# Start-up of layer 0: loading of the memory key/value weights and the first tensor-engine work

A Trainium2 kernel in raw Bass, reviewed for correctness before it was run.

## The reference

~~~python
import jax, jax.numpy as jnp
from jax import lax
import numpy as np
D_MODEL = 1024
BATCH = 1
SEQ = 256
DEPTH = 2
GRID_W = 64
N_MEM = 256
HEAD_DIM = 64
NORM_EPS = 1e-6
MEM_HEADS = 4
MEM_DIM = MEM_HEADS * HEAD_DIM
MIX_DIM = D_MODEL - MEM_DIM
NA_HEADS = MIX_DIM // HEAD_DIM
NA_WIN_H = 8
NA_WIN_W = 16
NA_QBLK_W = 16
NA_KBLK_W = NA_QBLK_W + NA_WIN_W
NA_IN = 3 * MIX_DIM + MEM_DIM
GLA_HEADS = 4
GLA_DK = MIX_DIM // 2 // GLA_HEADS
GLA_DV = MIX_DIM // GLA_HEADS
GLA_GATE_RANK = 16
GLA_TAU = 16.0
GLA_CHUNK = 64
GLA_IN = 2 * GLA_HEADS * GLA_DK + 2 * MIX_DIM + 2 * GLA_GATE_RANK + MEM_DIM
N_GROUPS = 4
EXPERTS_PER_GROUP = 8
N_EXPERTS = N_GROUPS * EXPERTS_PER_GROUP
TOP_K = 2
EXPERT_FF = 512
MOE_BLOCK = 256
N_NA_LAYERS = (DEPTH + 1) // 2
N_GLA_LAYERS = DEPTH // 2
kernel_name = "hybrid_na_gla_hmoe_encoder"
def rms_norm(x, g):
    xf = x.astype(jnp.float32)
    y = xf * lax.rsqrt(jnp.mean(xf * xf, axis=-1, keepdims=True) + NORM_EPS)
    return (y * g.astype(jnp.float32)).astype(x.dtype)
def neighbourhood_attention(q, k, v, rpb):
    B, T, H, Dh = q.shape
    rows = T // GRID_W
    kh = min(NA_WIN_H, rows)
    ncb = GRID_W // NA_QBLK_W
    n_keys = kh * NA_KBLK_W
    scale = HEAD_DIM ** -0.5
    qcol = np.arange(GRID_W).reshape(ncb, NA_QBLK_W)
    kcol = (np.clip(np.arange(ncb) * NA_QBLK_W - NA_WIN_W // 2, 0, GRID_W - NA_KBLK_W)[:, None]
            + np.arange(NA_KBLK_W))
    cstart = np.clip(qcol - NA_WIN_W // 2, 0, GRID_W - NA_WIN_W)
    col_in = ((kcol[:, None, :] >= cstart[:, :, None])
              & (kcol[:, None, :] < cstart[:, :, None] + NA_WIN_W))
    dcol = np.clip(kcol[:, None, :] - qcol[:, :, None], 1 - NA_WIN_W, NA_WIN_W - 1) + NA_WIN_W - 1
    rstart = np.clip(np.arange(rows) - kh // 2, 0, rows - kh)
    drow = rstart[:, None] + np.arange(kh)[None, :] - np.arange(rows)[:, None] + NA_WIN_H - 1
    bias = rpb.astype(jnp.float32)[:, drow[:, :, None, None, None], dcol[None, None]]
    bias = jnp.where(col_in[None, None, None], bias, -jnp.inf)
    bias = bias.transpose(1, 0, 3, 4, 2, 5).reshape(rows, H, ncb, NA_QBLK_W, n_keys)
    kg = k.reshape(B, rows, GRID_W, H, Dh)
    vg = v.reshape(B, rows, GRID_W, H, Dh)
    qg = q.reshape(B, rows, GRID_W, H, Dh).transpose(1, 0, 2, 3, 4)
    def row_block(args):
        r0, q_row, b_row = args
        def gather(a):
            a = lax.dynamic_slice_in_dim(a, r0, kh, axis=1)[:, :, kcol]
            return a.transpose(0, 2, 1, 3, 4, 5).reshape(B, ncb, n_keys, H, Dh)
        k_blk, v_blk = gather(kg), gather(vg)
        q_blk = q_row.reshape(B, ncb, NA_QBLK_W, H, Dh)
        s = jnp.einsum('bjqhd,bjnhd->bhjqn', q_blk, k_blk,
                       preferred_element_type=jnp.float32) * scale + b_row
        p = jax.nn.softmax(s, axis=-1).astype(v.dtype)
        o = jnp.einsum('bhjqn,bjnhd->bjqhd', p, v_blk)
        return o.reshape(B, GRID_W, H, Dh)
    out = lax.map(row_block, (jnp.asarray(rstart, jnp.int32), qg, bias))
    return out.transpose(1, 0, 2, 3, 4).reshape(B, T, H * Dh)
def gla_chunked(q, k, v, log_a):
    B, T, H, dk = q.shape
    dv = v.shape[-1]
    c = GLA_CHUNK
    n = T // c
    chunk = lambda a: a.reshape(B, n, c, H, a.shape[-1]).transpose(0, 1, 3, 2, 4)
    q, k, v, log_a = chunk(q), chunk(k), chunk(v), chunk(log_a)
    b = jnp.cumsum(log_a, axis=3)
    b_mid = b[:, :, :, c // 2 - 1:c // 2]
    b_last = b[:, :, :, -1:]
    a = jnp.einsum('bnhid,bnhjd->bnhij', q * jnp.exp(b - b_mid), k * jnp.exp(b_mid - b))
    a = jnp.where(jnp.tril(jnp.ones((c, c), dtype=bool)), a, 0.0)
    o_intra = jnp.einsum('bnhij,bnhjv->bnhiv', a, v)
    q_st = jnp.moveaxis(q * jnp.exp(b), 1, 0)
    k_st = jnp.moveaxis(k * jnp.exp(b_last - b), 1, 0)
    v_st = jnp.moveaxis(v, 1, 0)
    dec = jnp.moveaxis(jnp.exp(b_last[:, :, :, 0]), 1, 0)
    def step(S, xs):
        qs, ks, vs, d = xs
        o = jnp.einsum('bhid,bhdv->bhiv', qs, S)
        S = S * d[..., None] + jnp.einsum('bhjd,bhjv->bhdv', ks, vs)
        return S, o
    S0 = jnp.zeros((B, H, dk, dv), jnp.float32)
    _, o_inter = lax.scan(step, S0, (q_st, k_st, v_st, dec))
    o = o_intra + jnp.moveaxis(o_inter, 0, 1)
    return o.transpose(0, 1, 3, 2, 4).reshape(B, T, H, dv)
def gla_mixer(u, gate_up, gate_bias, out_norm):
    B, T, _ = u.shape
    kd = GLA_HEADS * GLA_DK
    q, k, v, g, r_f, r_b, mq = jnp.split(
        u, np.cumsum([kd, kd, MIX_DIM, MIX_DIM, GLA_GATE_RANK, GLA_GATE_RANK]), axis=-1)
    heads = lambda a, d: a.astype(jnp.float32).reshape(B, T, GLA_HEADS, d)
    q = heads(q, GLA_DK) * (GLA_DK ** -0.5)
    k = heads(k, GLA_DK)
    v = heads(v, GLA_DV)
    def log_decay(r, d):
        z = (r @ gate_up[d]).astype(jnp.float32) + gate_bias[d].astype(jnp.float32)
        return heads(jax.nn.log_sigmoid(z) / GLA_TAU, GLA_DK)
    flip = lambda a: a[:, ::-1]
    o_fwd = gla_chunked(q, k, v, log_decay(r_f, 0))
    o_bwd = flip(gla_chunked(flip(q), flip(k), flip(v), flip(log_decay(r_b, 1))))
    o = rms_norm(o_fwd + o_bwd, out_norm).astype(u.dtype).reshape(B, T, MIX_DIM)
    return o * jax.nn.silu(g), mq
def memory_attention(mq, mkv):
    B, T, _ = mq.shape
    q = mq.reshape(B, T, MEM_HEADS, HEAD_DIM)
    k, v = jnp.split(mkv, 2, axis=-1)
    k = k.reshape(B, -1, MEM_HEADS, HEAD_DIM)
    v = v.reshape(B, -1, MEM_HEADS, HEAD_DIM)
    s = jnp.einsum('bthd,bmhd->bhtm', q, k, preferred_element_type=jnp.float32) * (HEAD_DIM ** -0.5)
    p = jax.nn.softmax(s, axis=-1).astype(v.dtype)
    return jnp.einsum('bhtm,bmhd->bthd', p, v).reshape(B, T, MEM_DIM)
def hierarchical_moe(x, w_group, b_group, w_router, b_router, w1, w3, w2):
    B, T, D = x.shape
    xt = x.reshape(-1, D)
    n_tok = xt.shape[0]
    g_prob = jax.nn.softmax((xt @ w_group).astype(jnp.float32) + b_group.astype(jnp.float32), axis=-1)
    g_gate, g_idx = lax.top_k(g_prob, 1)
    e_logits = ((xt @ w_router).astype(jnp.float32) + b_router.astype(jnp.float32)
                ).reshape(n_tok, N_GROUPS, EXPERTS_PER_GROUP)
    e_logits = jnp.take_along_axis(e_logits, g_idx[:, :, None], axis=1)[:, 0]
    top_l, top_i = lax.top_k(e_logits, TOP_K)
    gate = jax.nn.softmax(top_l, axis=-1) * g_gate
    expert = g_idx * EXPERTS_PER_GROUP + top_i
    n_asg = n_tok * TOP_K
    a_exp = expert.reshape(-1)
    a_tok = jnp.repeat(jnp.arange(n_tok, dtype=jnp.int32), TOP_K)
    a_w = gate.reshape(-1)
    order = jnp.argsort(a_exp)
    s_exp = a_exp[order]
    counts = jnp.zeros((N_EXPERTS,), jnp.int32).at[a_exp].add(1)
    padded = (counts + MOE_BLOCK - 1) // MOE_BLOCK * MOE_BLOCK
    start = jnp.cumsum(counts) - counts
    pend = jnp.cumsum(padded)
    pstart = pend - padded
    dest = pstart[s_exp] + jnp.arange(n_asg, dtype=jnp.int32) - start[s_exp]
    n_blocks = -(-n_asg // MOE_BLOCK) + N_EXPERTS
    n_rows = n_blocks * MOE_BLOCK
    row_tok = jnp.full((n_rows,), n_tok, jnp.int32).at[dest].set(a_tok[order])
    row_w = jnp.zeros((n_rows,), x.dtype).at[dest].set(a_w[order].astype(x.dtype))
    block_start = jnp.arange(n_blocks, dtype=jnp.int32) * MOE_BLOCK
    block_exp = jnp.minimum(jnp.sum(block_start[:, None] >= pend[None, :], axis=1), N_EXPERTS - 1)
    x_pad = jnp.concatenate([xt, jnp.zeros((1, D), xt.dtype)], axis=0)
    xb = x_pad[row_tok].reshape(n_blocks, MOE_BLOCK, D)
    def expert_block(args):
        xi, e = args
        return (jax.nn.silu(xi @ w1[e]) * (xi @ w3[e])) @ w2[e]
    yb = lax.map(expert_block, (xb, block_exp)).reshape(n_rows, D)
    y = jnp.zeros((n_tok + 1, D), x.dtype).at[row_tok].add(yb * row_w[:, None])[:n_tok]
    return y.reshape(B, T, D)
def setup_inputs(seed: int = 0) -> dict:
    key = jax.random.key(seed)
    ks = jax.random.split(key, 21)
    nrm = lambda k, shape, s: jax.random.normal(k, shape, jnp.float32) * s
    D = D_MODEL
    return {
        "x": nrm(ks[0], (BATCH, SEQ, D), 1.0),
        "mem": nrm(ks[1], (BATCH, N_MEM, D), 1.0),
        "mem_norm": 1.0 + nrm(ks[2], (D,), 0.02),
        "final_norm": 1.0 + nrm(ks[3], (D,), 0.02),
        "norm_mix": 1.0 + nrm(ks[4], (DEPTH, D), 0.02),
        "norm_ffn": 1.0 + nrm(ks[5], (DEPTH, D), 0.02),
        "w_mem_kv": nrm(ks[6], (DEPTH, D, 2 * MEM_DIM), D ** -0.5),
        "w_out": nrm(ks[7], (DEPTH, D, D), D ** -0.5),
        "na_w_in": nrm(ks[8], (N_NA_LAYERS, D, NA_IN), D ** -0.5),
        "na_rpb": nrm(ks[9], (N_NA_LAYERS, NA_HEADS, 2 * NA_WIN_H - 1, 2 * NA_WIN_W - 1), 0.1),
        "gla_w_in": nrm(ks[10], (N_GLA_LAYERS, D, GLA_IN), D ** -0.5),
        "gla_gate_up": nrm(ks[11], (N_GLA_LAYERS, 2, GLA_GATE_RANK, GLA_HEADS * GLA_DK), GLA_GATE_RANK ** -0.5),
        "gla_gate_bias": nrm(ks[12], (N_GLA_LAYERS, 2, GLA_HEADS * GLA_DK), 0.1),
        "gla_out_norm": 1.0 + nrm(ks[13], (N_GLA_LAYERS, GLA_DV), 0.02),
        "moe_w_group": nrm(ks[14], (DEPTH, D, N_GROUPS), D ** -0.5),
        "moe_b_group": nrm(ks[15], (DEPTH, N_GROUPS), 0.01),
        "moe_w_router": nrm(ks[16], (DEPTH, D, N_EXPERTS), D ** -0.5),
        "moe_b_router": nrm(ks[17], (DEPTH, N_EXPERTS), 0.01),
        "moe_w1": nrm(ks[18], (DEPTH, N_EXPERTS, D, EXPERT_FF), D ** -0.5),
        "moe_w3": nrm(ks[19], (DEPTH, N_EXPERTS, D, EXPERT_FF), D ** -0.5),
        "moe_w2": nrm(ks[20], (DEPTH, N_EXPERTS, EXPERT_FF, D), EXPERT_FF ** -0.5),
    }
def reference(x, mem, mem_norm, final_norm, norm_mix, norm_ffn, w_mem_kv, w_out,
              na_w_in, na_rpb, gla_w_in, gla_gate_up, gla_gate_bias, gla_out_norm,
              moe_w_group, moe_b_group, moe_w_router, moe_b_router, moe_w1, moe_w3, moe_w2):
    B, T, _ = x.shape
    mem_n = rms_norm(mem, mem_norm)
    for i in range(DEPTH):
        h = rms_norm(x, norm_mix[i])
        mkv = mem_n @ w_mem_kv[i]
        j = i // 2
        if i % 2 == 0:
            u = h @ na_w_in[j]
            q, k, v, mq = jnp.split(u, [MIX_DIM, 2 * MIX_DIM, 3 * MIX_DIM], axis=-1)
            hd = lambda a: a.reshape(B, T, NA_HEADS, HEAD_DIM)
            mix = neighbourhood_attention(hd(q), hd(k), hd(v), na_rpb[j])
        else:
            mix, mq = gla_mixer(h @ gla_w_in[j], gla_gate_up[j], gla_gate_bias[j], gla_out_norm[j])
        att = memory_attention(mq, mkv)
        x = x + jnp.concatenate([mix, att], axis=-1) @ w_out[i]
        x = x + hierarchical_moe(rms_norm(x, norm_ffn[i]), moe_w_group[i], moe_b_group[i],
                                 moe_w_router[i], moe_b_router[i], moe_w1[i], moe_w3[i], moe_w2[i])
    return rms_norm(x, final_norm)
_drawn_inputs = setup_inputs
def setup_inputs(seed=0):
    import zlib
    import numpy as np
    out = dict(_drawn_inputs(seed))
    spreads = {}
    factors = {'mem_norm': 8.0,
     'final_norm': 27.043,
     'moe_b_group': 29.672,
     'na_rpb': 4.206,
     'gla_gate_up': 4.6,
     'gla_gate_bias': 8.0,
     'gla_out_norm': 31.44,
     'moe_b_router': 8.0,
     'norm_ffn': 2.672}
    for name, (base, spread) in spreads.items():
        noise = np.random.default_rng([zlib.crc32(name.encode()), seed]).standard_normal(out[name].shape)
        drawn = base * np.exp(spread * noise) if base else spread * noise
        out[name] = __import__('jax').numpy.asarray(drawn.astype(out[name].dtype))
    for name, factor in factors.items():
        out[name] = (out[name] * factor).astype(out[name].dtype)
    return out
~~~

## The kernel before

This version passed the check below.

Parts that the change does not touch are left out, as marked.

~~~python
from contextlib import ExitStack
import concourse.bass as bass
from concourse import mybir
F32 = mybir.dt.float32
I32 = mybir.dt.int32
ALU = mybir.AluOpType
ACT = mybir.ActivationFunctionType
AX_X = mybir.AxisListType.X
P = 128
D = 1024
T = 256
TT = T // P
KC = D // P
EPS = 1e-6
GRID = 64
DH = 64
MIX = 768
NPAIR = 6
MPAIR = 2
RPB_H, RPB_W = 15, 31
NA_DR = 6
HG, DK, DV, CH = 4, 96, 192, 64
NCH = T // CH
NG, EG = 4, 8
NE = NG * EG
FF = 512
E4 = 4
CAP = 32
NQ = NE // E4
SELS = 2 * NQ + 2
FILLS = 12
SLOT = 4096
RSLOTS = 6
SLOTS = 8
PAIRS = NQ // 2
LAPS = 2 * FILLS // SLOTS
BIG = 1e30
C_ID, C_ONE, C_TRI, C_IOTA, C_IOTAM, C_THR, C_NAM, C_MF, C_MB = 0, 128, 256, 384, 416, 448, 456, 520, 584
C_END = 648
NBANK = {0: (0, 2), 1: (4, 6), 2: (4, 6), 3: (0, 2), 4: (6, 0)}
KVB, WOB, OB, KSTB, RTB = (0, 2), ((0, 2), (4, 2)), (2, 0), (0, 1, 7, 6), (0, 4)
i_xs = {0: 0, 1: 1, 3: 2}
N1 = NPAIR + MPAIR
SMALL = 16 * 16
# ... lines 45 to 63 left out
def build(nc, x, mem, mem_norm, final_norm, norm_mix, norm_ffn, w_mem_kv, w_out, na_w_in, na_rpb, gla_w_in,
          gla_gate_up, gla_gate_bias, gla_out_norm, moe_w_group, moe_b_group, moe_w_router, moe_b_router,
          moe_w1, moe_w3, moe_w2, consts, out):
    with ExitStack() as ctx:
        def sb(name, shape, dt=F32):
            return ctx.enter_context(nc.sbuf_tensor(name, shape, dt))
        def sem(name):
            return ctx.enter_context(nc.semaphore(name))
# ... lines 72 to 90 left out
        ARENA = 15360
        arena = sb("arena", [P, ARENA])
        def cut(off, *dims, parts=P):
            n = 1
            for v in dims:
                n *= v
            assert off + n <= ARENA
            v = arena[0:parts, off:off + n]
            if len(dims) == 1:
                return v
            names = "abcde"[:len(dims)]
            return v.rearrange(f"p ({' '.join(names)}) -> p {' '.join(names)}",
                               **{names[i]: dims[i] for i in range(1, len(dims))})
        ps = ctx.enter_context(nc.psum_tensor("ps", [P, 8, 512], F32))
        ident = cst[:, C_ID:C_ID + P]
        ones = cst[:, C_ONE:C_ONE + P]
        tri = cst[:, C_TRI:C_TRI + P]
        iota = cst[:, C_IOTA:C_IOTA + 32]
        iotam = cst[:, C_IOTAM:C_IOTAM + 32]
        rpbt = cut(0, 2 * NPAIR, NA_DR, GRID)
        v0 = cut(4608, TT, MIX)
        qk = cut(6144, 2, 2, T)
        mqT0 = cut(7168, MPAIR, T)
        prob0 = cut(7680, 2, TT, T)
        pT0 = xs[:, 0, :].rearrange("p (h a k) -> p h a k", h=2, a=TT)
        memT = cut(ARENA - 2048, KC, T)
        v1 = cut(0, TT, MIX)
        g1 = cut(1536, TT, MIX)
        qT = cut(3072, HG, T, parts=DK)
        kT = cut(4096, HG, T, parts=DK)
        bcum = cut(5120, 2, HG * T, parts=DK)
        qi = cut(7168, 2, HG * T, parts=DK)
        ki = cut(9216, 2, HG * T, parts=DK)
        qs = cut(11264, 2, HG * T, parts=DK)
        ks = cut(13312, 2, HG * T, parts=DK)
        mqT1 = mixT[:, 6:8, :]
        prob1 = mixT[:, 0:4, :].rearrange("p (h a) k -> p h a k", h=2)
        pT1 = cut(3072, 2, TT, T)
        ksT = xs[:, :, :].rearrange("p a d -> p (a d)")[:, 0:2 * TT * HG * DK].rearrange(
            "p (d a h c) -> p d a h c", d=2, a=TT, h=HG)
        rT = xs[0:32, :, :].rearrange("p a d -> p (a d)")[:, 1792:2048]
        amask = cut(3072, 2, HG, TT, CH)
        asum = cut(4096, HG, TT, CH)
        state = cut(5120, 2, 3, HG, DV, parts=DK)
        sig1 = cut(13312, TT, MIX)
        ppos = cut(0, TT, NE + E4)
        wtok = cut(80, TT, NE + E4)
        sel = cut(160, TT, E4, CAP)
        selw = cut(416, TT, E4, CAP)
        selwT = cut(672, TT, P)
        xsel = cut(928, KC, P)
        sg = cut(1952, FF)
        act = cut(2464, FF)
        actT = cut(2976, FF // P, P)
        yb = cut(3488, D)
        lg = cut(4512, TT, NG + NE)
        t4a = cut(4600, TT, NG)
        goh = cut(4608, TT, NG)
        gpen = cut(4616, TT, NG)
        me = cut(4624, TT, NE)
        oh1 = cut(4688, TT, NE)
        oh2 = cut(4752, TT, NE)
        t32a = cut(4816, TT, NE)
        t32b = cut(4880, TT, NE)
        msk = cut(4944, TT, NE)
        sc = cut(5008, 16, TT)
        cmp8 = cut(5040, 8)
        ntmp = cut(5048, 2)
        mixT_as_tokens = mixT[:, :, :].rearrange("p c t -> p (c t)").rearrange("p (a d) -> p a d", a=TT)
        fin = hT[:, :, :].rearrange("p c t -> p (c t)").rearrange("p (a d) -> p a d", a=TT)
        fnorm = mixT[:, 0:4, :].rearrange("p c t -> p (c t)")
        arena_slots = cut(5120, SLOTS - RSLOTS, SLOT)
        sqj = hT[:, :, :].rearrange("p c t -> p (c t)")
        def norm_src(i):
            return mixT_as_tokens if i == 0 else xres
        s_x, s_mem, s_cst, s_rpb, s_small = sem("x_in"), sem("mem_in"), sem("const_in"), sem("rpb_in"), sem("small_in")
        s_gain = sem("gains_in")
        s_gup0 = sem("gup_zeroed")
        s_scrap = sem("scrap_written")
        s_fn = sem("final_norm_in")
        s_out = sem("out_written")
        ring_in = [sem(f"ring_in{i}") for i in range(SLOTS)]
        ring_used = sem("ring_used")
        dchain = sem("dve_chain")
        sp_spare = sem("sp_spare")
        fin_ready = sem("final_ready")
        next_round = sem("next_round")
        n_sq = sem("squares")
        n_var = sem("variance")
        n_sd = sem("deviation")
        n_xs = sem("scaled")
        n_tr = sem("transposed")
        n_hT = sem("normed")
        kv_mm = [sem(f"memkv_mm{i}") for i in range(2)]
        kv_cp = [sem(f"memkv_cp{i}") for i in range(2)]
        v_mm = [sem(f"v_mm{i}") for i in range(2)]
        v_cp = [sem(f"v_cp{i}") for i in range(2)]
        mq_cp = [sem(f"mq_cp{i}") for i in range(2)]
        qk_mm, qk_cp = sem("qk_mm"), sem("qk_cp")
        at_sc = sem("scores")
        at_mx = sem("negmax")
        at_ex = sem("exps")
        at_p = sem("probs")
        at_tr = sem("probsT_mm")
        at_pT = sem("probsT")
        at_o = sem("pv_mm")
        at_oT = sem("mixT")
        s_mask = sem("rpb_masked")
        res = [sem(f"mixed{i}") for i in range(2)]
        wo_mm = sem("wout_tile0")
        mq_mm = sem("mq_mm")
        r_mm, r_cp, z_mm, z_sb = sem("rank_mm"), sem("rank_cp"), sem("z_mm"), sem("z_biased")
        gq_mm, gq_cp = sem("gla_qk_mm"), sem("gla_qk_cp")
        g_mm, g_cp, g_ex = sem("g_mm"), sem("g_cp"), sem("g_sigmoid")
        l_na, l_ex, l_ln = sem("neg_abs"), sem("ls_exp"), sem("ls_ln")
        d_b, d_mid, d_last = sem("b_cum"), sem("b_minus_mid"), sem("last_minus_b")
        e_done = sem("decay_exps")
        q_in, k_in, q_st, k_st = sem("q_intra"), sem("k_intra"), sem("q_state"), sem("k_state")
        kst_mm, kst_cp = sem("k_stateT_mm"), sem("k_stateT")
        a_mm, a_cp = sem("a_mm"), sem("a_masked")
        u_mm, u_st = sem("u_mm"), sem("state_ready")
        o_mm, o_sq, o_var, o_sd, o_mix = sem("o_mm"), sem("o_squares"), sem("o_variance"), sem("o_dev"), sem("o_mix")
        m_tr, m_cp = sem("mix_tr"), sem("mix_cp")
        resets = sem("scan_resets")
        rt_mm = [sem(f"logits{i}") for i in range(2)]
        rt_d = [sem(f"exp_in{i}") for i in range(2)]
        rt_e = [sem(f"exp_out{i}") for i in range(2)]
        rt_m = [sem(f"routed{i}") for i in range(2)]
        rt_p = [sem(f"positions{i}") for i in range(2)]
        rt_n = [sem(f"rounds{i}") for i in range(2)]
        moe_done = [sem(f"moe_done{i}") for i in range(2)]
        class Quads:
            def __init__(self, tag):
                self.sel_ready = sem(f"sel_ready_{tag}")
                self.selT_mm = sem(f"selT_mm_{tag}")
                self.gathered = sem(f"gathered_{tag}")
                self.xsel_ready = sem(f"xsel_ready_{tag}")
                self.selwT_ready = sem(f"selwT_ready_{tag}")
                self.exp_done = sem(f"exp_done_{tag}")
                self.silu = sem(f"silu_{tag}")
                self.act_ready = sem(f"act_ready_{tag}")
                self.actT_mm = sem(f"actT_mm_{tag}")
                self.actT_ready = sem(f"actT_ready_{tag}")
                self.yb_ready = sem(f"yb_ready_{tag}")
                self.scattered = sem(f"scattered_{tag}")
                self.added = sem(f"added_{tag}")
        PRE0 = 10
        B1 = PRE0 + NQ * FILLS + 1
        PRE1 = B1 + 10
        def rows(w, c0, c1):
            return w.rearrange("(p k) n -> p k n", k=KC)[:, :, c0:c1]
        def slot_view(slot):
            return ring[:, slot * SLOT:(slot + 1) * SLOT] if slot < RSLOTS else arena_slots[:, slot - RSLOTS, :]
        def region(slot, off, n, k):
            a = ring[:, slot * SLOT + off:slot * SLOT + off + n * k]
            return a.rearrange("p (k n) -> p k n", k=k)
        win0, win1 = na_w_in[0], gla_w_in[0]
        KV_FILL = FILLS
        kvw = [region(0, 0, 512, KC),
               slot_view((PRE0 + KV_FILL) % SLOTS).rearrange("p (k n) -> p k n", k=KC)]
        vw0 = region(1, 0, MIX, KC)
        mqw0 = region(1, MIX * KC, 256, KC)
        qkw = [[region(3 + p // 2, (p % 2) * 2048 + t * 1024, P, KC) for t in range(2)] for p in range(NPAIR)]
        wow = [[region(s, 0, D, 4) for s in (0, 1)], [region(s, 0, D, 4) for s in (3, 4)]]
        rw1 = region(3, 0, 288, KC)
        qkw1 = [[region(4, (3 * t + j) * P * KC, P, KC) for j in range(3)] for t in range(2)]
        vgw1 = region(0, 0, 2 * MIX, KC)
        wo_src = [[w_out[l][512 * i:512 * i + 512, :].rearrange("(c p) n -> p c n", p=P) for i in range(2)]
                  for l in range(2)]
        stream0 = [(0, 0, kvw[0], rows(w_mem_kv[0], 0, 512)),
                   (1, 0, vw0, rows(win0, 2 * MIX, 3 * MIX)),
                   (2, 0, mqw0, rows(win0, 3 * MIX, 3 * MIX + 256))]
        for p in range(NPAIR):
            for t in range(2):
                stream0.append((3 + p // 2, 0, qkw[p][t], rows(win0, t * MIX + p * P, t * MIX + p * P + P)))
        stream0 += [(0, 1, wow[0][0], wo_src[0][0]), (1, 3, wow[0][1], wo_src[0][1])]
        stream1 = [(3, B1 - 7, rw1, rows(win1, 3 * MIX, 3 * MIX + 288)),
                   *[(5, B1 - 5, qkw1[t][j][:, :, c0:c0 + n], rows(win1, t * HG * DK + w0, t * HG * DK + w0 + n))
                     for t in range(2) for j in range(3) for c0, w0, n in ((0, j * DK, DK), (DK, 3 * DK + 32 * j, 32))],
                   (2, B1, vgw1, rows(win1, MIX, 3 * MIX)),
                   (3, B1 + 1, wow[1][0], wo_src[1][0]),
                   (4, B1 + 3, wow[1][1], wo_src[1][1])]
        count = [0] * SLOTS
        arrive0, arrive1 = [], []
        for slot, _, _, _ in stream0:
            count[slot] += 16
            arrive0.append((ring_in[slot], count[slot]))
        base0 = list(count)
        for n in range(NQ * FILLS + 1):
            count[(PRE0 + n) % SLOTS] += 16
        for slot, _, _, _ in stream1:
            count[slot] += 16
            arrive1.append((ring_in[slot], count[slot]))
        base1 = list(count)
        first, more = Quads("first"), Quads("more")
        class Run:
            def __init__(self, sig, slot0, ring_in, ring_used, in_base, used_base):
                self.sig, self.slot0, self.ring_in, self.ring_used = sig, slot0, ring_in, ring_used
                self.in_base, self.used_base = in_base, used_base
            def fill(self, pair, n):
                slot = (self.slot0 + n) % SLOTS
                return slot, pair * (LAPS * 16) + ((n // SLOTS + 1) * 16 + self.in_base[slot])
            def used(self, pair, n):
                return pair * (2 * FILLS) + (self.used_base + n)
        main = [Run(first, PRE0 % SLOTS, ring_in, ring_used, base0, PRE0),
                Run(first, 5, ring_in, ring_used, base1, PRE1)]
        more_in, more_used = [sem(f"more_in{i}") for i in range(SLOTS)], sem("more_used")
        extra = Run(more, 0, more_in, more_used, [0] * SLOTS, SLOTS)
        w1v = [moe_w1[l].rearrange("e (p k) f -> p e (k f)", k=KC) for l in range(2)]
        w3v = [moe_w3[l].rearrange("e (p k) f -> p e (k f)", k=KC) for l in range(2)]
        w2v = [moe_w2[l].rearrange("e (j p) n -> j p e n", p=P) for l in range(2)]
        def rounds(eng, l):
            hi = eng.value_load(nround[0:1, l:l + 1], min_val=0, max_val=(l + 1) * (T // CAP - 1))
            return (eng.value_load(nround[0:1, 0:1], min_val=0, max_val=T // CAP - 1) if l else 0), hi
        def small_loads():
            loads = [(gnorm[:], gla_out_norm[0:1, :].to_broadcast([P, DV])),
                     (gcol[:, 3, :], norm_mix[1].rearrange("(p k) -> p k", k=KC))]
            for l in range(2):
                loads += [(gcol[:, 2 + 2 * l, :], norm_ffn[l].rearrange("(p k) -> p k", k=KC)),
                          (wlog[:, l, :, 0:NG], moe_w_group[l].rearrange("(p k) n -> p k n", k=KC)),
                          (wlog[:, l, :, NG:NG + NE], moe_w_router[l].rearrange("(p k) n -> p k n", k=KC)),
                          (rbias[:, l, 0:NG], moe_b_group[l:l + 1, :].to_broadcast([P, NG])),
                          (rbias[:, l, NG:NG + NE], moe_b_router[l:l + 1, :].to_broadcast([P, NE]))]
            for d in range(2):
                loads += [(gup[16 * d:16 * d + 16, d, :], gla_gate_up[0, d])]
            assert SMALL == 16 * (len(loads) + 2)
            return loads
        block = ctx.enter_context(nc.Block())
        @block.sync
        def _(sp):
            sp.dma_start(mixT_as_tokens, mem[0].rearrange("(a p) d -> p a d", p=P)).then_inc(s_mem, 16)
            sp.dma_start(xres[:], x[0].rearrange("(a p) d -> p a d", p=P)).then_inc(s_x, 16)
            def fill(stream):
                for slot, need, dst, src in stream:
                    if need:
                        sp.wait_ge(ring_used, need)
                    sp.dma_start(dst, src).then_inc(ring_in[slot], 16)
            def quad_fills(rn, l, pair, g, n0):
                for f in range(FILLS):
                    slot, _ = rn.fill(pair, n0 + f)
                    sp.wait_ge(rn.ring_used, rn.used(pair, n0 + f - SLOTS + 1))
                    dst = slot_view(slot).rearrange("p (e n) -> p e n", e=E4)
                    if f < 8:
                        src = (w1v, w3v)[f // 4][l][:, bass.ds(g * E4, E4), (f % 4) * 1024:(f % 4) * 1024 + 1024]
                    else:
                        src = w2v[l][f - 8][:, bass.ds(g * E4, E4), :]
                    sp.dma_start(dst, src).then_inc(rn.ring_in[slot], 16)
            def experts(l):
                with sp.Fori(0, PAIRS - 1 if l == 0 else PAIRS) as pair:
                    for s in range(2):
                        quad_fills(main[l], l, pair, pair * 2 + s, s * FILLS)
                if l == 0:
                    last = PAIRS - 1
                    quad_fills(main[0], 0, last, NQ - 2, 0)
                    slot, _ = main[0].fill(last, KV_FILL)
                    sp.wait_ge(ring_used, main[0].used(last, KV_FILL - SLOTS + 1))
                    sp.dma_start(kvw[1], rows(w_mem_kv[1], 0, 512)).then_inc(ring_in[slot], 16)
                    quad_fills(main[0], 0, last, NQ - 1, FILLS + 1)
                sp.wait_ge(rt_n[l], 1)
                lo, hi = rounds(sp, l)
                with sp.If(hi > lo):
                    sp.wait_ge(ring_used, (B1, PRE1 + NQ * FILLS)[l])
                    with sp.Fori(lo, hi) as r:
                        with sp.Fori(0, PAIRS) as pair:
                            for s in range(2):
                                quad_fills(extra, l, r * PAIRS + pair, pair * 2 + s, s * FILLS)
                    sp.wait_ge(moe_done[l], 1)
                    sp.sem_inc(sp_spare, 1)
            sp.sem_inc(more_used, SLOTS)
            fill(stream0)
            experts(0)
            fill(stream1)
            experts(1)
            sp.wait_ge(s_out, 32)
        @block.gpsimd
        def _(pool):
            nc.gpsimd.memset(gup[:], 0.0).then_inc(s_gup0, 1)
            pool.wait_ge(s_gup0, 1)
            pool.wait_ge(ring_in[1], 16)
            for r in range(2):
                for i in range(NA_DR):
                    src = bass.AP(tensor=na_rpb.tensor, offset=na_rpb.offset + (i + 5 - r) * RPB_W + 15 - (GRID - 1),
                                  ap=[[1, GRID], [RPB_H * RPB_W, 2 * NPAIR], [1, GRID]])
                    pool.dma_start(rpbt[64 * r:64 * r + 64, :, i, :], src).then_inc(s_rpb, 16)
            pool.wait_ge(s_cst, 16)
            pool.wait_ge(s_rpb, 16 * 2 * NA_DR)
            rows_of = rpbt.rearrange("p h i c -> p (h i) c")
            nc.gpsimd.tensor_tensor(rows_of, rows_of, cst[:, C_NAM:C_NAM + GRID].unsqueeze(1).to_broadcast(
                [P, 2 * NPAIR * NA_DR, GRID]), ALU.add).then_inc(s_mask, 1)
            for dst, src in small_loads():
                pool.dma_start(dst, src).then_inc(s_small, 16)
            with nc.allow_non_contiguous_dma(reason="768 gate biases, feature on the partition"):
                for d in range(2):
                    pool.dma_start(gbias[:, d, :], gla_gate_bias[0, d].rearrange("(h p) -> p h", p=DK)).then_inc(s_small, 16)
            pool.wait_ge(moe_done[0], 1)
            kc = ks.rearrange("p d (n c) -> p d n c", c=CH)
            nc.gpsimd.memset(ks, 1.0).then_inc(resets, 1)
            pool.wait_ge(resets, 1)
            nc.gpsimd.memset(kc[:, 0, :, 0:1], 0.0).then_inc(resets, 1)
            nc.gpsimd.memset(kc[:, 1, :, CH - 1:CH], 0.0).then_inc(resets, 1)
        @block.tensor
        def _(pe):
            def arrived(a):
                pe.wait_ge(*a)
            def keep_warm(n, bank):
                for _ in range(n):
                    pe.matmul(ps[:, bank, :], ident, cst[:, 0:512], start=True, stop=True)
            def transpose_tile(i, src, a, bank):
                for k in range(KC):
                    t = pe.transpose(ps[:, bank + k // 4, (k % 4) * P:(k % 4) * P + P], src[:, a, k::KC], ident)
                t.then_inc(n_tr, 1)
            def transposes(i, src):
                for a in range(TT):
                    pe.wait_ge(n_xs, TT * i_xs[i] + a + 1)
                    transpose_tile(i, src, a, NBANK[i][a])
            def mem_kv(l):
                w = kvw[l]
                if l == 0:
                    arrived(arrive0[0])
                else:
                    slot, there = main[0].fill(PAIRS - 1, KV_FILL)
                    pe.wait_ge(ring_in[slot], there)
                for m in range(MPAIR):
                    for k in range(KC):
                        t = pe.matmul(ps[:, KVB[l], m * T:(m + 1) * T], w[:, k, m * P:(m + 1) * P], memT[:, k, :],
                                      start=k == 0, stop=k == KC - 1)
                t.then_inc(kv_mm[l], 1)
                for a in range(TT):
                    for k in range(KC):
                        t = pe.matmul(ps[:, KVB[l] + 1, a * 256:a * 256 + 256], memT[:, k, a * P:(a + 1) * P], w[:, k, 256:512],
                                      start=k == 0, stop=k == KC - 1)
                t.then_inc(ring_used, 1)
            def token_rows(w, n0, a, half, bank):
                for k in range(KC):
                    t = pe.matmul(ps[:, bank, 0:384], hT[:, k, a * P:(a + 1) * P],
                                  w[:, k, n0 + 384 * half:n0 + 384 * half + 384], start=k == 0, stop=k == KC - 1)
                return t
            def scores(l, p, q_of, k_of):
                for a in range(TT):
                    for h in range(2):
                        r = slice(64 * h, 64 * h + 64)
                        t = pe.matmul(ps[:, 2 + h, a * T:(a + 1) * T], q_of[r, a * P:(a + 1) * P], k_of[r, :],
                                      start=True, stop=True)
                t.then_inc(at_sc, 1)
            def probs_T(n, prob):
                pe.wait_ge(at_p, n + 1)
                for h in range(2):
                    for a in range(TT):
                        for kt in range(TT):
                            t = pe.transpose(ps[:, 4 + h, kt * T + a * P:kt * T + a * P + P],
                                             prob[:, h, a, kt * P:(kt + 1) * P], ident)
                t.then_inc(at_tr, 1)
            def weighted(n, pT, v_of):
                pe.wait_ge(at_pT, n + 1)
                for h in range(2):
                    for kt in range(TT):
                        t = pe.matmul(ps[64 * h:64 * h + 64, 6, 0:T], v_of(h, kt), pT[:, h, kt, :],
                                      start=kt == 0, stop=kt == TT - 1)
                t.then_inc(at_o, 1)
            def out_proj(l, a, chunks, last):
                for c in chunks:
                    for half in range(2):
                        t = pe.matmul(ps[:, WOB[l][a] + half, :], mixT[:, c, a * P:(a + 1) * P],
                                      wow[l][c // 4][:, c % 4, 512 * half:512 * half + 512],
                                      start=c == 6, stop=c == last)
                return t
            def logits(l, a):
                pe.wait_ge(s_small, SMALL)
                pe.wait_ge(n_hT, TT * (2 * l + 2) + a + 1)
                for k in range(KC):
                    t = pe.matmul(ps[:, RTB[l], a * 64:a * 64 + NG + NE], hT[:, k, a * P:(a + 1) * P], wlog[:, l, k, :],
                                  start=k == 0, stop=k == KC - 1)
                return t
            def route(l):
                rb = RTB[l]
                logits(l, 1).then_inc(rt_mm[l], 1)
                keep_warm(5, 7)
                pe.wait_ge(rt_m[l], 1)
                pe.matmul(ps[:, rb + 1, 0:NE], tri, msk[:, 0, :], start=True, stop=True)
                pe.matmul(ps[:, rb + 1, NE:2 * NE], ones, msk[:, 0, :], start=True, stop=False)
                pe.matmul(ps[:, rb + 1, NE:2 * NE], tri, msk[:, 1, :], start=False, stop=True).then_inc(rt_p[l], 1)
                pe.matmul(ps[:, rb + 2, 0:NE], ones, msk[:, 0, :], start=True, stop=False)
                pe.matmul(ps[:, rb + 2, 0:NE], ones, msk[:, 1, :], start=False, stop=True).then_inc(rt_p[l], 1)
            def quad(rn, c, pair, n0, sel_count, warm=0):
                pe.wait_ge(rn.sig.sel_ready, sel_count)
                for k in range(KC):
                    for a in range(TT):
                        t = pe.matmul(ps[:, k // 4, (k % 4) * P:(k % 4) * P + P], xs[:, a, k::KC],
                                      sel[:, a].rearrange("p e s -> p (e s)"), start=a == 0, stop=a == TT - 1)
                t.then_inc(rn.sig.gathered, 1)
                pe.wait_ge(rn.sig.sel_ready, sel_count + 1)
                for a in range(TT):
                    t = pe.transpose(ps[:, 2, a * P:(a + 1) * P], selw[:, a].rearrange("p e s -> p (e s)"), ident)
                t.then_inc(rn.sig.selT_mm, 1)
                for f in range(8):
                    if f % 2 == 0 and f < 4:
                        pe.wait_ge(rn.sig.xsel_ready, c * 2 + f // 2 + 1)
                    slot, there = rn.fill(pair, n0 + f)
                    pe.wait_ge(rn.ring_in[slot], there)
                    for kk in range(2):
                        k = 2 * (f % 4) + kk
                        for e in range(E4):
                            o = e * 1024 + kk * FF
                            t = pe.matmul(ps[32 * e:32 * e + 32, 4 + f // 4, :], xsel[:, k, 32 * e:32 * e + 32],
                                          slot_view(slot)[:, o:o + FF], start=k == 0, stop=k == KC - 1, tile_position=(0, 32 * e))
                    t.then_inc(rn.ring_used, 1)
                pe.wait_ge(rn.sig.act_ready, c + 1)
                for j in range(4):
                    t = pe.transpose(ps[:, 3, j * P:(j + 1) * P], act[:, j * P:(j + 1) * P], ident)
                t.then_inc(rn.sig.actT_mm, 1)
                pe.wait_ge(rn.sig.actT_ready, c + 1)
                for j in range(4):
                    keep_warm(warm, 2)
                    f = 8 + j
                    slot, there = rn.fill(pair, n0 + f)
                    pe.wait_ge(rn.ring_in[slot], there)
                    for half in range(2):
                        for e in range(E4):
                            o = e * D + half * 512
                            t = pe.matmul(ps[32 * e:32 * e + 32, 6 + half, :], actT[:, j, 32 * e:32 * e + 32],
                                          slot_view(slot)[:, o:o + 512], start=j == 0, stop=j == 3, tile_position=(0, 32 * e))
                    t.then_inc(rn.ring_used, 1)
                pe.wait_ge(rn.sig.selwT_ready, c + 1)
                pe.wait_ge(rn.sig.yb_ready, c * 2 + 2)
                for a in range(TT):
                    for half in range(2):
                        t = pe.matmul(ps[:, 4 + 2 * a + half, :], selwT[:, a, :], yb[:, half * 512:half * 512 + 512],
                                      start=True, stop=True)
                    t.then_inc(rn.sig.scattered, 1)
            def experts(l):
                with pe.Fori(0, PAIRS - 1) as pair:
                    for s in range(2):
                        quad(main[l], pair * 2 + (l * NQ + s), pair, s * FILLS, pair * 4 + (l * SELS + 1 + 2 * s))
                last = PAIRS - 1
                quad(main[l], l * NQ + NQ - 2, last, 0, l * SELS + 2 * NQ - 3)
                if l == 0:
                    mem_kv(1)
                    pe.wait_ge(kv_cp[1], 2)
                quad(main[l], l * NQ + NQ - 1, last, FILLS + (l == 0), l * SELS + 2 * NQ - 1, 2)
                if l == 0:
                    keep_warm(6, 2)
                pe.wait_ge(rt_n[l], 1)
                lo, hi = rounds(pe, l)
                with pe.If(hi > lo):
                    with pe.Fori(lo, hi) as r:
                        with pe.Fori(0, PAIRS) as pair:
                            for s in range(2):
                                quad(extra, r * NQ + pair * 2 + s, r * PAIRS + pair, s * FILLS,
                                     r * SELS + pair * 4 + (2 * s + 1))
            def v_na(p):
                return lambda h, kt: v0[:, kt, p * P + 64 * h:p * P + 64 * h + 64]
            def v_mem(l, m):
                return lambda h, kt: vm[:, l, kt, m * P + 64 * h:m * P + 64 * h + 64]
            pe.wait_ge(s_cst, 16)
            transposes(0, mixT_as_tokens)
            transposes(1, xs)
            pe.wait_ge(n_hT, TT)
            mem_kv(0)
            pe.wait_ge(n_hT, TT * 2)
            arrived(arrive0[2])
            for m in range(MPAIR):
                for k in range(KC):
                    t = pe.matmul(ps[:, 2, m * T:(m + 1) * T], mqw0[:, k, m * P:(m + 1) * P], hT[:, k, :],
                                  start=k == 0, stop=k == KC - 1)
            t.then_inc(mq_mm, 1)
            pe.wait_ge(mq_cp[0], 1)
            pe.wait_ge(kv_cp[0], 2)
            scores(0, 0, mqT0[:, 0, :], kTm[:, 0, 0, :])
            arrived(arrive0[1])
            for m in range(MPAIR):
                if m == 1:
                    pe.wait_ge(v_cp[0], 1)
                token_rows(vw0, 0, m, 0, 0)
                t = token_rows(vw0, 0, m, 1, 1)
                t.then_inc((v_mm[0], ring_used)[m], m + 1)
                probs_T(m, prob0)
                if m == 0:
                    scores(0, 1, mqT0[:, 1, :], kTm[:, 0, 1, :])
                else:
                    pe.wait_ge(at_oT, 1)
                weighted(m, pT0, v_mem(0, m))
            pe.wait_ge(v_cp[0], TT)
            for p in range(NPAIR):
                n = MPAIR + p
                if p % 2 == 0:
                    arrived(arrive0[3 + 2 * p + 3])
                if p >= 2:
                    pe.wait_ge(qk_cp, 2 * (p - 1))
                for t_ in range(2):
                    for k in range(KC):
                        t = pe.matmul(ps[:, p % 2, t_ * T:(t_ + 1) * T], qkw[p][t_][:, k, :], hT[:, k, :],
                                      start=k == 0, stop=k == KC - 1)
                t.then_inc(qk_mm if p % 2 == 0 else ring_used, 1)
                if p >= 1:
                    probs_T(n - 1, prob0)
                pe.wait_ge(qk_cp, 2 * (p + 1))
                scores(0, n, qk[:, p % 2, 0, :], qk[:, p % 2, 1, :])
                if p >= 1:
                    pe.wait_ge(at_oT, n - 1)
                    weighted(n - 1, pT0, v_na(p - 1))
            arrived(arrive0[15])
            arrived(arrive0[16])
            pe.wait_ge(at_oT, N1 - 2)
            out_proj(0, 0, (6, 7, 0, 1, 2, 3), 5)
            probs_T(N1 - 1, prob0)
            pe.wait_ge(at_oT, N1 - 1)
            out_proj(0, 0, (4,), 5)
            weighted(N1 - 1, pT0, v_na(NPAIR - 1))
            out_proj(0, 1, (6,), 5)
            pe.wait_ge(at_oT, N1)
            out_proj(0, 0, (5,), 5).then_inc(ring_used, 2)
            out_proj(0, 1, (7, 0, 1, 2), 5)
            pe.wait_ge(res[0], 1)
            transpose_tile(2, xres, 0, NBANK[2][0])
            out_proj(0, 1, (3, 4), 5)
            logits(0, 0)
            out_proj(0, 1, (5,), 5).then_inc(ring_used, 2)
            pe.wait_ge(res[0], 2)
            transpose_tile(2, xres, 1, NBANK[2][1])
            route(0)
            experts(0)
            pe.wait_ge(moe_done[0], 1)
            transposes(3, xs)
            pe.wait_ge(n_hT, TT * 4)
            arrived(arrive1[0])
            for k in range(KC):
                t = pe.matmul(ps[0:32, 4, 0:T], rw1[:, k, 0:32], hT[:, k, :], start=k == 0, stop=k == KC - 1)
            t.then_inc(r_mm, 1)
            for m in range(MPAIR):
                for k in range(KC):
# ... lines 621 to 944 left out
        def _(dve):
            V = nc.vector
# ... lines 947 to 1151 left out
            MID, LAST = (CH // 2 - 1, CH // 2), (CH - 1, 0)
# ... lines 1153 to 1229 left out
def kernel(**inputs):
# ... lines 1231 to 1237 left out
    for name in NAMES:
        a = np.ascontiguousarray(data[name])
        arrays[f"in_{name}"] = a
        args.append(nc.dram_tensor(f"in_{name}", a.shape, mybir.dt.from_np(a.dtype), kind="ExternalInput").ap())
    o = nc.dram_tensor("out_0", (1, T, D), F32, kind="ExternalOutput").ap()
# ... lines 1243 to 1245 left out
NAMES = ["x", "mem", "mem_norm", "final_norm", "norm_mix", "norm_ffn", "w_mem_kv", "w_out", "na_w_in", "na_rpb",
# ... lines 1247 to 1249 left out
~~~

## The change

The memory key/value weights of layer 0 are loaded as two transfers of 256 columns each. The key projection can then start once its own half has landed, and the value projection waits on a separate semaphore for the second half. Two dummy matmuls are issued as soon as the constants arrive, so that the tensor engine is busy before the first transposes. The results should be unchanged; only the start of the kernel should get shorter.

~~~diff
--- before.py
+++ after.py
@@ -164,8 +164,9 @@
         def norm_src(i):
             return mixT_as_tokens if i == 0 else xres
         s_x, s_mem, s_cst, s_rpb, s_small = sem("x_in"), sem("mem_in"), sem("const_in"), sem("rpb_in"), sem("small_in")
         s_gain = sem("gains_in")
+        s_memv = sem("memory_v_weights_in")
         s_gup0 = sem("gup_zeroed")
         s_scrap = sem("scrap_written")
         s_fn = sem("final_norm_in")
         s_out = sem("out_written")
@@ -256,9 +257,9 @@
         qkw1 = [[region(4, (3 * t + j) * P * KC, P, KC) for j in range(3)] for t in range(2)]
         vgw1 = region(0, 0, 2 * MIX, KC)
         wo_src = [[w_out[l][512 * i:512 * i + 512, :].rearrange("(c p) n -> p c n", p=P) for i in range(2)]
                   for l in range(2)]
-        stream0 = [(0, 0, kvw[0], rows(w_mem_kv[0], 0, 512)),
+        stream0 = [(0, 0, kvw[0][:, :, 0:256], rows(w_mem_kv[0], 0, 256)),
                    (1, 0, vw0, rows(win0, 2 * MIX, 3 * MIX)),
                    (2, 0, mqw0, rows(win0, 3 * MIX, 3 * MIX + 256))]
         for p in range(NPAIR):
             for t in range(2):
@@ -356,9 +357,11 @@
                                 quad_fills(extra, l, r * PAIRS + pair, pair * 2 + s, s * FILLS)
                     sp.wait_ge(moe_done[l], 1)
                     sp.sem_inc(sp_spare, 1)
             sp.sem_inc(more_used, SLOTS)
-            fill(stream0)
+            fill(stream0[0:1])
+            sp.dma_start(kvw[0][:, :, 256:512], rows(w_mem_kv[0], 256, 512)).then_inc(s_memv, 16)
+            fill(stream0[1:])
             experts(0)
             fill(stream1)
             experts(1)
             sp.wait_ge(s_out, 32)
@@ -414,8 +417,10 @@
                     for k in range(KC):
                         t = pe.matmul(ps[:, KVB[l], m * T:(m + 1) * T], w[:, k, m * P:(m + 1) * P], memT[:, k, :],
                                       start=k == 0, stop=k == KC - 1)
                 t.then_inc(kv_mm[l], 1)
+                if l == 0:
+                    pe.wait_ge(s_memv, 16)
                 for a in range(TT):
                     for k in range(KC):
                         t = pe.matmul(ps[:, KVB[l] + 1, a * 256:a * 256 + 256], memT[:, k, a * P:(a + 1) * P], w[:, k, 256:512],
                                       start=k == 0, stop=k == KC - 1)
@@ -541,8 +546,9 @@
                 return lambda h, kt: v0[:, kt, p * P + 64 * h:p * P + 64 * h + 64]
             def v_mem(l, m):
                 return lambda h, kt: vm[:, l, kt, m * P + 64 * h:m * P + 64 * h + 64]
             pe.wait_ge(s_cst, 16)
+            keep_warm(2, 7)
             transposes(0, mixT_as_tokens)
             transposes(1, xs)
             pe.wait_ge(n_hT, TT)
             mem_kv(0)
~~~

## The check

The check is the build for the chip, then a run in the instruction-level simulator with its race detector on. The run must end, and the outputs must be finite and agree with the reference within bounds. The ways it can end:

A. it passes
B. a data race: two accesses to the same memory (SBUF, PSUM or DRAM) that nothing orders, a PSUM bank conflict among them
C. a semaphore race: a wait that different increments can meet, or an increment or clear that is not ordered with a wait and can change what the wait sees
D. deadlock or hang: instructions wait on each other for ever, whether the build finds the cycle, the simulator stops, or the run times out
E. NaN or inf turns up in an output or on the way
F. wrong values: finite, but they differ from the reference by more than the check allows
G. a read of memory that was never written or still holds another tile's data, or an access out of bounds
H. the build refuses the kernel: no space, an operand or instruction that the hardware rules do not allow, or a check of the builder such as low-precision accumulation
I. the chip stops the program with an error

## The review, before the run

**Slot 0 of the ring, the split load.** `kvw[0]` is `region(0, 0, 512, KC)`, a [128, 8, 512] view.
- SP writes columns 0:256 through `stream0[0]` and 256:512 through the new `dma_start`. The destinations are disjoint, and the sources `rows(w_mem_kv[0], 0, 256)` and `rows(w_mem_kv[0], 256, 512)` match them in shape, [128, 8, 256].
- Both keep a contiguous last dimension of 1 KiB. Sliced destinations of this kind already exist in the `qkw1[t][j][:, :, c0:c0 + n]` loads.

**Readers.** In `mem_kv(0)` the K loop reads `w[:, k, m * P:(m + 1) * P]` for m = 0, 1, which is columns 0:256. It runs behind `arrived(arrive0[0])`, that is `ring_in[0] >= 16`. The V loop reads `w[:, k, 256:512]` behind the new `pe.wait_ge(s_memv, 16)`. The split falls exactly on the boundary between the two loops.

**Reuse of slot 0.** The next writer is `(0, 1, wow[0][0], ...)`, which needs `ring_used >= 1`.
- The first `ring_used` increment is on the last V matmul of `mem_kv(0)`. PE reaches it only after both `ring_in[0] >= 16` and `s_memv >= 16`.
- So both halves have landed and been read before the overwrite. The chain is DMA, `s_memv`, PE, `ring_used`, SP, DMA.

**Counts.**
- `stream0` keeps its 17 entries, so `arrive0[1]`, `[2]`, `[3 + 2 * p + 3]`, `[15]` and `[16]` point where they did.
- The `count` loop still gives slot 0 a value of 16, then 32 after `wow[0][0]`. `base0` and every `Run.fill` value are unchanged.
- The extra transfer goes to its own semaphore, so it cannot fill `ring_in[0]` early. Putting it on `ring_in[0]` would have shifted every later target.
- `s_memv` gets one increment of 16 and has one wait for 16, with no clear and no loop. No different increment can meet that wait.

**Layer 1.** `mem_kv(1)` still loads all 512 columns in one DMA on the ring slot. The new wait is under `if l == 0`, so PE does not wait on the wrong semaphore.

**Progress.** SP issues both halves with no wait before them, since `need` is 0 for the first entry and the bare `dma_start` has none. `fill(stream0[0:1])` followed by `fill(stream0[1:])` keeps the order and omits nothing. `pool.wait_ge(ring_in[1], 16)` is still served.

**`keep_warm(2, 7)`.**
- It follows `pe.wait_ge(s_cst, 16)` and reads `ident` and `cst[:, 0:512]`. The pool waits for the same 16 before it reads columns 456:520, so that count covers the whole slice.
- The output is 512 fp32 values, one full bank. The mask scale `BIG = 1e30` is finite, and the same call with the same operands already runs in `route`.

**Bank 7.** `NBANK[1][1]` is 6, so tile 1 of `transposes(1, xs)` writes banks 6 and 7 after the dummy matmuls.
- Both writers are PE, in program order, and readers of bank 7 wait for `n_tr`, which follows the transposes.
- The dummy matmuls leave written-bits set in bank 7. The transposes must therefore overwrite rather than add. `probs_T` transposes repeatedly into banks 4 and 5 that hold earlier results, and that version passed.
- `transposes(0, ...)` uses banks 0 to 3 and does not touch bank 7.

**Least trusted place.** Bank 7 during start-up deserves the least trust, because the ACT code and most of the DVE code are not shown and `s_scrap` ("scrap_written") hints at some dummy output. If that output were in PSUM bank 7, the new matmuls would collide with it. The visible junk target `sqj` is a view of `hT` in SBUF, and no visible ACT or DVE line puts scratch in PSUM.

**Build limits.** About 138 semaphores are visible after the change. The Trainium skill's main page gives 256 per core, of which some are reserved; one more should still fit. No SBUF or PSUM is added.

**Numerics.** The same products are summed in the same order, so the values are identical.

Chances: A 94%, B 2%, C 1%, D 1%, E 0.3%, F 0.5%, G 0.5%, H 0.5%, I 0.2%.

Forecast: A

## The result

The version passed the check.

## Which parts matter

Each of these was run through the same check:

- the change without its part at lines 360 to 360 (from `fill(stream0)`) of the kernel before: deadlocked ("DeadlockException: Deadlock detected! / simulate(): machine quiescent with 63 timeline(s) still parked — deadlock: /   core 0 I-1007: parked on DeviceAcquire { device: Engine { engine: PE, component: WAIT_STAGE }, role: OTHER, parts: DeviceParts { mask: 65535, mode: 0 } }")
- the change without its part at lines 418 to 418 (from `for a in range(TT):`) of the kernel before: failed with a data race ("RaceCondition: Single-core race (core 0) / READ(ring) without proper synchronization with prior op WRITE(ring) that updates memory_v_weights_in to 16, but this READ only waited on memory_v_weights_in >= 0. The prior op is SDMA packets on HWDGE queue of SP (qSPDynamicHW) engines 0,1,2,3,4,5,6,7,8,9,10,11,12,13,14,15 (#3 on engine 0). / Prior Instruction I-56 :  SP DMACopy out=[dt.float32@ring_set+256:[[24576, 128], [512, 8], [1, 256]]] in=[dt.float32@in_w_mem_kv_set+256:[[512, 1024], [1, 1], [1, 256]]] queue=qSPDynamicHW mode=Copy oob_is_err=True cce_op=A")

## Why

The run passed, and two runs with a part left out show what the passing version rests on.

**The second half of the weights.** SP issues `sp.dma_start(kvw[0][:, :, 256:512], rows(w_mem_kv[0], 256, 512)).then_inc(s_memv, 16)`. PE reads those columns as `w[:, k, 256:512]` in the V loop of `mem_kv(0)`. Only `pe.wait_ge(s_memv, 16)` orders the two.

With that wait left out, the check reported a data race. The READ(ring) "only waited on memory_v_weights_in >= 0", against a WRITE whose output starts at `ring_set+256` with pattern `[[24576, 128], [512, 8], [1, 256]]`. That is columns 256:512 of each of the eight 512-wide rows in slot 0. So the earlier wait on `arrive0[0]` covers the first half only, although both transfers go out on SP's queue one after the other.

**The increment behind the wait.** In code order, SP's load comes first, in the sync block; the PE wait comes later, in `mem_kv`. The run without the SP part kept `fill(stream0)` and lost the second transfer, while the wait stayed. The simulator reported a deadlock with a PE instruction parked. The message as printed names no semaphore, but the code leaves one reading. `s_memv` then has no increment anywhere, so PE never passes the wait and never posts the first `ring_used`. SP in turn stops at the `stream0` entry that needs `ring_used` 1, the load of `wow[0][0]` into slot 0. The root is a missing increment.

**The first half.** The K loop reads `w[:, k, m * P:(m + 1) * P]` for m = 0 and 1, so columns 0:256. That is exactly what the narrowed first entry of `stream0` loads. A split at a lower column would leave part of the K loop behind the wrong semaphore (not run).

**The ring's counts.** `stream0` keeps 17 entries, so each `arrive0` index and `base0` stay as they were. The new transfer counts on its own semaphore. Posting it to `ring_in[0]` would add 16 that the `count` loop does not know of. The wait for 16 could then be met by a mix of the two transfers' increments (not run).

**Reuse of slot 0.** `(0, 1, wow[0][0], wo_src[0][0])` waits for one `ring_used`, which `mem_kv(0)` posts on its last V matmul, behind both arrival waits. Posting it after the K loop would let `wow[0][0]` overwrite columns still to be read (not run).

**Layer 1.** `kvw[1]` is still one load of 512 columns, and the new wait stands under `if l == 0`.

**Bank 7.** `keep_warm(2, 7)` writes with `start=True, stop=True`. The next visible writer is the second tile of `transposes(1, xs)`, since `NBANK[1]` is (4, 6) and that tile fills banks 6 and 7. Both run on PE in program order, and PE posts `n_tr` only after the transposes. The passing run shows no conflict there and no wrong values.

The evidence does not settle whether the start got faster, nor what `keep_warm(2, 7)` contributes: no run left it out and no timing is shown. The narrowing of `stream0[0]` was not left out either. With the full 512 columns kept, both transfers would write columns 256:512 with nothing between them to order the writes (not run).

## On a chip

The pass shows ordering and values, not time: whether two dummy matmuls raise the tensor clock is open, since the Trainium skill's page on TensorE says the clock follows a free-running activity window of about 3.4 µs. The split itself rests on full completion counts of 16 on separate semaphores, which the skill's DMA page gives as the sign that all data has landed. No run on a chip is shown.

## The review in hindsight

The forecast of A was right. The step that decided it was matching the split to the readers: "The split falls exactly on the boundary between the two loops", with `ring_in[0] >= 16` named for the K loop and `s_memv` for the V loop. The two runs with a part left out confirm the second half of that pairing; the wait for the K loop was not left out: without the `s_memv` wait there is a race on columns 256:512, and without the load there is a deadlock. The review also followed the first `ring_used` back to both arrivals, which closes the reuse of slot 0.

One inference was weaker than it was worded. From the pool's read of `C_NAM`, columns 456:520, it concluded that the count of 16 on `s_cst` "covers the whole slice" 0:512. That read says nothing of columns 0:456. The visible waits make a single load likely, and the passing run raised no fault there, but the load itself stands in lines left out.

Bank 7 was named as the least trusted place because of the code left out. The run showed no conflict there.

## What to carry to other kernels

When one load is split in two so that one half can be read while the other is still in flight, list every read of the destination and give each half its own completion semaphore and its own wait. A wait on the first transfer does not cover the second, even on the same queue: the run without the second wait was a data race. Add the wait and its increment together, since the wait without the load ended in a deadlock. Then check that the semaphore that frees the buffer is posted only after reads of both halves.
